# A change to a kernel

A Trainium2 kernel in Tile for eight cores. Each change is traced through the code before it is run; then its result is given, and at the end why.

## The inputs

From the reference program:

~~~python
D_MODEL = 1024
BATCH = 1
SEQ = 256
DEPTH = 2
N_MEM = 256
XA_HEADS = 4
XA_HEAD_DIM = D_MODEL // XA_HEADS
POOL_WINDOWS = (2, 4, 8, 16)
POOL_GROUP_DIM = D_MODEL // 8
POOL_WIDTH = len(POOL_WINDOWS) * POOL_GROUP_DIM
SSM_HEAD_DIM = 64
SSM_INNER = D_MODEL
SSM_HEADS = SSM_INNER // SSM_HEAD_DIM
SSM_GROUPS = 2
SSM_STATE = 128
SSM_CONV = 4
SSM_CHUNK = 128
SSM_GN = SSM_GROUPS * SSM_STATE
SSM_CONV_DIM = SSM_INNER + 2 * SSM_GN
AB_IN = POOL_WIDTH + SSM_INNER + SSM_CONV_DIM + SSM_HEADS
AB_OUT = POOL_WIDTH + SSM_INNER
CONF_DIM = D_MODEL
CONF_KERNEL = 31
SC_DIM = D_MODEL
SC_KERNEL = 3
CD_IN = 2 * CONF_DIM + 3 * SC_DIM
CD_OUT = CONF_DIM + SC_DIM
MLP_HIDDEN = 4 * D_MODEL
N_EVEN = (DEPTH + 1) // 2
N_ODD = DEPTH // 2
RMS_EPS = 1e-6
LN_EPS = 1e-5
kernel_name = 'hybrid_pool_ssd_conformer_shortconv'
~~~

The reference program's inputs, by name, type and shape, before any split over the cores:

~~~text
x: bfloat16 [1, 256, 1024]
mem: bfloat16 [1, 256, 1024]
norm_gains: bfloat16 [2, 6, 1024]
xa_wq: bfloat16 [2, 1024, 1024]
xa_wkv: bfloat16 [2, 1024, 2048]
xa_wo: bfloat16 [2, 1024, 1024]
mlp_w1: bfloat16 [2, 1024, 4096]
mlp_w2: bfloat16 [2, 4096, 1024]
ab_w_in: bfloat16 [1, 1024, 3088]
pool_w: bfloat16 [1, 4, 128, 128]
pool_scale: bfloat16 [1, 512]
ssm_conv_w: bfloat16 [1, 4, 1536]
ssm_conv_b: bfloat16 [1, 1536]
ssm_dt_bias: bfloat16 [1, 16]
ssm_a_log: bfloat16 [1, 16]
ssm_d: bfloat16 [1, 16]
ssm_norm: bfloat16 [1, 1024]
ab_w_out: bfloat16 [1, 1536, 1024]
cd_w_in: bfloat16 [1, 1024, 5120]
conf_dw_w: bfloat16 [1, 31, 1024]
conf_dw_b: bfloat16 [1, 1024]
conf_ln_g: bfloat16 [1, 1024]
conf_ln_b: bfloat16 [1, 1024]
sc_conv_w: bfloat16 [1, 3, 1024]
cd_w_out: bfloat16 [1, 2048, 1024]
~~~

## The kernel

This version passes the check below. Parts that the changes do not touch are left out, as marked.

~~~python
import numpy as np
import ml_dtypes
import concourse.bass as bass
from concourse import mybir
BF = mybir.dt.bfloat16
F32 = mybir.dt.float32
ACT = mybir.ActivationFunctionType
OP = mybir.AluOpType
AX = mybir.AxisListType
ALL = ("core_a", "core_b", "hbm")
PAIR = ("core_a", "core_b")
def input_shard_spec():
# ... lines 13 to 29 left out
def _constants():
# ... lines 31 to 37 left out
    banks = []
# ... lines 39 to 42 left out
def kernel(tc, ins, outs):
    nc = tc.nc
    groups = [list(range(8))]
# ... lines 46 to 48 left out
    half = pid % 2
# ... lines 50 to 53 left out
    V, S, T, G = nc.vector, nc.scalar, nc.tensor, nc.gpsimd
    Q = nc.sync
# ... lines 56 to 58 left out
        tc.tile_pool(name="ps", bufs=6, space=bass.MemoryType.PSUM) as psp,
        tc.tile_pool(name="pf", bufs=2, space=bass.MemoryType.PSUM) as pfp,
        tc.manual_schedule(),
    ):
        def st(shape, dt, name, tag=None):
            return sb.tile(shape, dt, name=name, tag=tag) if tag else sb.tile(shape, dt, name=name)
        def tmp(shape, dt, name):
            n = 4 if dt is F32 else 2
            for d in shape[1:]:
                n *= d
            return tmp_pool.tile(shape, dt, name=name, tag=f"tmp{n}", bufs=6 if n <= 512 else (8 if n <= 1024 else 2))
        def bank(dt=F32):
            return psp.tile([128, 512 if dt is F32 else 1024], dt, name="bank", tag="bank")
        def fbank(dt=F32):
            return pfp.tile([128, 512 if dt is F32 else 1024], dt, name="fbank", tag="fbank")
# ... lines 74 to 79 left out
        ident_t = st([128, 128], BF, "ident_t")
        ident = ident_t[:]
# ... lines 82 to 84 left out
        Q.dma_start(out=xt[0][:], in_=ins["x"][0, 0:128, :])
        S.dma_start(out=ident, in_=id_d[:, :])
        S.dma_start(out=gain_rows[:], in_=ins["norm_gains"][:, :, :].rearrange("l g (k p) -> (l g k) p", p=128))
        Q.dma_start(out=xt[1][:], in_=ins["x"][0, 128:256, :])
        S.dma_start(out=prow[0:48, :], in_=ins["ssm_conv_w"][0].rearrange("t (c p) -> (t c) p", p=128))
        S.dma_start(out=prow[48:60, :], in_=ins["ssm_conv_b"][0].rearrange("(c p) -> c p", p=128))
# ... lines 91 to 94 left out
        Q.dma_start(out=w_a[:, :, 0:64], in_=cols(win, pid * 64, 64))
        Q.dma_start(out=w_a[:, :, 64:66], in_=cols(win, pid * 2 + 3072, 2))
        for i, name in enumerate(("ssm_dt_bias", "ssm_a_log", "ssm_d")):
# ... lines 98 to 103 stand in the diff
            Q.dma_start(out=w_ab[i][:], in_=cols(win, starts[i], 128))
        cst = st([128, 8 * 128], BF, "cst")
        Q.dma_start(out=cst[:], in_=cst_d[:, :])
# ... lines 107 to 109 left out
        pool_m = st([128, 512], BF, "pool_m")
        Q.dma_start(out=pool_m[:], in_=pw_d[bass.ds(quad * 128, 128), :])
        pool_w = st([64, 128], BF, "pool_w")
        Q.dma_start(out=pool_w[:], in_=ins["pool_w"][0, 0])
        w_out = ins["ab_w_out"]
        wo_pool = st([128, 1024], BF, "wo_pool")
        Q.dma_start(out=wo_pool[:], in_=w_out[0, bass.ds(quad * 128, 128), :])
        wo_ssm = st([128, 1024], BF, "wo_ssm")
        Q.dma_start(out=wo_ssm[:], in_=w_out[0, bass.ds(pid * 128 + 512, 128), :])
        mem_t = [st([128, 1024], BF, f"mem{i}") for i in range(2)]
        for i in range(2):
# ... lines 121 to 136 stand in the diff
            if after is not None:
                d, a = t[0:1], after[0:1]
                while len(d.shape) > 2:
# ... lines 140 to 143 left out
        def load(t, src, after=None):
            gate(t, after)
            Q.dma_start(out=t[:], in_=src)
        def load_k(l, after=None):
            wk[l] = st([128, 8, 256], BF, f"wk{l}", "wk")
            load(wk[l], kv[l, :, bass.ds(quad * 256, 256)].rearrange("(k p) c -> p k c", p=128), after)
        def load_q(l, after=None):
            wq[l] = st([128, 8, 256], BF, f"wq{l}", "wq")
            load(wq[l], ins["xa_wq"][l].rearrange("(k p) c -> p k c", p=128), after)
        def load_v(l, after=None):
            wv[l] = st([128, 8, 256], BF, f"wv{l}", "wv")
            load(wv[l], kv[l, :, bass.ds(quad * 256 + 1024, 256)].rearrange("(k p) c -> p k c", p=128), after)
        def load_o(l, after=None):
            wo[l] = st([128, 2, 1024], BF, f"wo{l}", "wo")
            load(wo[l], ins["xa_wo"][l].rearrange("(k p) c -> p k c", p=128), after)
        def load_w1(l, after=None):
            w1[l] = st([128, 8, 512], BF, f"w1_{l}", "w1")
            load(w1[l], ins["mlp_w1"][l].rearrange("(k p) c -> p k c", p=128), after)
        def load_w2(l, i, after=None):
            w2[l, i] = st([128, 2, 1024], BF, f"w2_{l}{i}", f"w2_{i}")
            load(w2[l, i], ins["mlp_w2"][l, 256 * i : 256 * i + 256].rearrange("(k p) c -> p k c", p=128), after)
        def load_cd(i, after=None):
            w_cd[i] = st([128, 8, 128], BF, f"w_cd{i}")
            load(w_cd[i], cols(ins["cd_w_in"], pid * 128 + 1024 * i, 128), after)
        wo_cd = st([128, 2, 1024], BF, "wo_cd")
        def load_cdo(after=None):
            gate(wo_cd, after)
# ... lines 171 to 192 stand in the diff
                sem_no[0] += 1
# ... lines 194 to 200 stand in the diff
            def scatter(dst, src):
                if len(src.shape) == 4:
                    send(dst, src, rearrange="R P S C F -> S P R C F")
                else:
                    send(dst, src, rearrange="R P S F -> S P R F")
            def evac(e, out, in_):
                if e == "A":
                    S.copy(out, in_)
                else:
                    V.tensor_copy(out, in_)
            ones = st([128, 512], BF, "ones")
# ... lines 212 to 215 left out
            eps6, eps5 = eps[:, 0:1], eps[:, 1:2]
# ... lines 217 to 219 left out
            u_pool = st([128, 2, 64], BF, "u_pool")
            xdt = st([128, 640], BF, "xdt")
            G.memset(xdt[:], 0.0)
            vp = st([128, 286], BF, "vp")
# ... lines 224 to 233 left out
            def warm(n):
                for _ in range(n):
                    ps = fbank()
                    T.matmul(ps[:], ones[:, 0:128], ones[:], start=True, stop=True)
            def rsqrt(out, in_, scale, e):
                S.activation(out, in_, ACT.Ln, bias=e, scale=scale)
                S.activation(out, out, ACT.Exp, scale=-0.5)
            hT = st([128, 8, 256], BF, "hT")
            junk = [tmp([128, 1024], BF, f"junk{i}") for i in range(2)]
# ... lines 243 to 246 left out
            warm(8)
            pg = fbank(BF)
            T.transpose(pg[:, 0:96], gain_rows[:], ident_t[0:96, 0:96])
            gains = st([128, 96], F32, "gains")
# ... lines 251 to 256 stand in the diff
                i = (l * 6 + g) * 8
                return gains[:, i : i + 8]
            def gb(ap, n):
                return ap.unsqueeze(2).to_broadcast([128, ap.shape[1], n])
            V.tensor_copy(pall[:], pp[:, 0:62])
            pcol = st([128, 3, 5], F32, "pcol")
            pv = pall[:, 0:60].rearrange("p (t c) -> p c t", c=12)
            for i, c in enumerate((pid, grp + 8, grp + 10)):
# ... lines 265 to 270 stand in the diff
                G.tensor_tensor(
                    dgc[:, 4 * i : 4 * i + 4, :], ident.unsqueeze(1).to_broadcast([128, 4, 128]),
                    gb(pcol[:, i, 0:4], 128), OP.mult,
                )
            dcol = st([128, 1], F32, "dcol")
            for h in range(2):
                r = slice(64 * h, 64 * h + 64)
                G.tensor_copy(dcol[r, :], heads_b[r, 2, h : h + 1])
            dgd = st([128, 128], BF, "dgd")
            G.tensor_scalar(dgd[:], ident, dcol[:], None, OP.mult)
            pairs = [((0, 1), (0, 2)), ((0, 3), (0, 4)), ((0, 5), (1, 0)), ((1, 1), (1, 2)), ((1, 3), (1, 4))]
# ... lines 282 to 300 stand in the diff
            def project(ps, w):
                for k in range(8):
                    T.matmul(ps, w[:, k, :], hT[:, k, :], start=k == 0, stop=k == 7)
# ... lines 304 to 312 left out
            S.activation(e[:], e[:], ACT.Exp, scale=-1.0)
            S.activation(e[:], e[:], ACT.Ln, bias=1.0)
# ... lines 315 to 321 stand in the diff
            V.tensor_copy(dAb[:], dA[:].rearrange("p i h -> p (i h)").unsqueeze(2).to_broadcast([128, 4, 128]))
            xbc = [tmp([128, 256], BF, f"xbc{i}") for i in range(3)]
            def silu(out, ps, bh, name):
# ... lines 325 to 336 left out
            def conv(i):
                ps = bank()
                for k in range(4):
                    T.matmul(ps[:, 0:256], dgc[:, 4 * i + k, :], ups[i][:, k : k + 256], start=k == 0, stop=k == 3)
                silu(xbc[i][:], ps[:, 0:256], phb[:, i : i + 1], f"c{i}")
            in_proj(0, "V")
            in_proj(1, "V")
            cs_ps = bank()
            T.matmul(cs_ps[:, 0:2], tri3[:, 0:128], dA[:, 0, :], start=True, stop=True)
            T.matmul(cs_ps[:, 2:4], ones[:, 0:128], dA[:, 0, :], start=True, stop=False)
# ... lines 347 to 354 stand in the diff
                T.matmul(ps[:, 0:384], dAb[:, h, :], tri3, start=True, stop=False)
                T.matmul(ps[:, 128:384], dAb[:, 2 + h, :], tri2, start=False, stop=False)
                T.matmul(ps[:, 0:384], ident, neg3, start=False, stop=True)
# ... lines 358 to 364 stand in the diff
            for i in range(2):
                V.tensor_tensor(
                    xdt[:, 256 * i : 256 * i + 384].rearrange("p (h c) -> p h c", h=2)[:, :, 0:64],
# ... lines 368 to 413 stand in the diff
                T.matmul(y_ps[:, 128:256], xdt[:, 256 + 128 * h : 384 + 128 * h], M[h][:, 256:384], start=False, stop=False)
            T.matmul(y_ps[:, 0:256], dgd[:], xsT[:], start=False, stop=True)
# ... lines 416 to 439 stand in the diff
                    parts[nm] = st([128, 2, 256], BF, f"{nm}T{l}", f"{nm}T")
                ps = fbank()
# ... lines 442 to 444 left out
            def u_B(l, i, n, e):
                if i == 0 and n == 0:
                    Bt[l] = st([128, 2, 1024], BF, f"B{l}", "Bt")
                ps = fbank()
                for j in range(2):
                    T.matmul(ps[:], parts["v"][:, j, 128 * i : 128 * i + 128], wo[l][:, j, 512 * n : 512 * n + 512], start=j == 0, stop=j == 1)
                evac(e, Bt[l][:, i, 512 * n : 512 * n + 512], ps[:])
            def units(l):
                u = []
                for nm in "kv":
# ... lines 455 to 470 stand in the diff
            for k in range(8):
# ... lines 472 to 538 stand in the diff
                out = ag[b][1]
                if send_r:
                    rsqrt(r_src[:], ps[:, 0:32], 1.0 / 1024, eps6)
                    gather(r_dst, r_src)
                else:
                    v2 = tmp([128, 32], F32, "v2")
                    V.tensor_scalar(v2[:], ps[:, 0:32], 1.0 / 1024, 1e-6, OP.mult, OP.add)
# ... lines 546 to 601 stand in the diff
                s_ps = bank()
# ... lines 603 to 605 left out
                V.tensor_copy(rh[:], r_dst[:, :, bass.ds(half * 16, 16)])
                rc_ps = bank()
                T.matmul(rc_ps[:, 0:2], rh[:].rearrange("p r t -> p (r t)"), pm[:], start=True, stop=True)
# ... lines 609 to 629 stand in the diff
                        for c in range(2):
                            for i in range(2):
                                d = 128 * (4 * p + 2 * c2 + c)
# ... lines 633 to 635 left out
            def part_at(p):
# ... lines 637 to 643 left out
                return ps[:, 0:128].rearrange("p (c t) -> p c t", c=4)
# ... lines 645 to 662 stand in the diff
                    V.tensor_tensor(hid[:, f, :], r[:], r[:], OP.mult)
                src, dst = rs[b]
                def w(f):
                    return w2[l, f // 2][:, f % 2, :]
                acc = [bank() for _ in range(4)]
                for c in range(4):
                    for f in range(3):
                        T.matmul(acc[c][:, 0:256], w(f)[:, 128 * c : 128 * c + 128], hid[:, f, :], start=f == 0, stop=False)
                for c in range(4):
# ... lines 672 to 706 stand in the diff
            S.activation(tg[:], tg[:], ACT.Tanh, scale=0.5)
# ... lines 708 to 718 left out
            vb = tmp([128, 256], BF, "vb")
            vsq = tmp([128, 256], BF, "vsq")
            stat = fbank()
# ... lines 722 to 731 stand in the diff
                        T.matmul(ps_s[:, 0:256], dg3[:, k, :], cp[:, k : k + 256], start=k == 0, stop=k == 2)
# ... lines 733 to 738 left out
# ... lines 739 to 752 stand in the diff
            V.tensor_tensor(var[:], lt[:, 0:2], lt[:, 0:2], OP.mult)
            V.tensor_tensor(var[:], lt[:, 2:4], var[:], OP.subtract)
            V.tensor_scalar(var[:], var[:], 0.0, None, OP.max)
# ... lines 756 to 765 stand in the diff
            T.matmul(lb[:, 0:256], grow[:], dst4[:, 2:4, :].rearrange("p i t -> p (i t)"), start=False, stop=True)
            zh = tmp([128, 256], F32, "zh")
            V.tensor_tensor(zh[:], lr[:, 0:256], vbg[:], OP.mult)
            V.tensor_tensor(zh[:], zh[:], lb[:, 0:256], OP.add)
            tl = tmp([128, 256], F32, "tl")
# ... lines 771 to 777 stand in the diff
                    for c in range(2):
                        d = 128 * (4 * p + 2 * c2 + c)
                        T.matmul(ps[:, 256 * c : 256 * c + 256], wo_cd[:, 0, d : d + 128], cfo[:], start=False, stop=True, skip_group_check=True)
# ... lines 781 to 800 stand in the diff
~~~

## The check

Each version is built for the chip and then run in the instruction-level simulator with its race detector on. The run must end, and the outputs must be finite and agree with the reference within bounds. A version can fail by a data race, a semaphore race, a deadlock, NaN or inf, wrong values, a read of memory that it has not written, or a refusal by the build. The simulator fills memory that was never written with NaN and refuses most reads of bytes that still belong to an earlier tile. Tile gives a tile its slot at its first write; tiles of one tag take their slots in the order in which the code first writes them, while other ready work may be reordered; a deadlock over slots is found when the kernel is built. The race detector takes semaphore waits and drains, with what follows from them, as order. Queue order serves between TensorE's matmuls and transposes, except in the row-tile case below; on another engine it does not order a compute instruction's write after an earlier compute instruction's read, whatever the distance. It also counts as data races, when nothing orders them, two engines on one PSUM bank and 32-partition quadrant, reads included; two matmuls from different row tiles of one tiling mode into one bank and quadrant; and two Pool instructions in which different Q7 cores both read or both write the same 16 partitions, the cores being counted from each operand's start partition. A wait on an engine's compute instruction covers its earlier compute instructions. Most reads of SBUF or PSUM bytes last written under another tensor's name are refused, padding included.

## Change 1, to the kernel above

~~~diff
--- before.py
+++ after.py
@@ -98,6 +98,9 @@
             G.dma_start(out=heads_b[:, i, :], in_=ins[name][0:1, :].partition_broadcast(128))
         G.dma_start(out=prow[60:61, :], in_=ins["ssm_norm"][:, :])
         G.dma_start(out=prow[61:62, :], in_=ins["pool_scale"][:, :])
+        prow2 = st([34, 128], BF, "prow2")
+        G.dma_start(out=prow2[0:31, :], in_=ins["conf_dw_w"][0])
+        G.dma_start(out=prow2[31:34, :], in_=ins["sc_conv_w"][0])
         w_ab = [st([128, 8, 128], BF, f"w_ab{i}") for i in range(4)]
         starts = (pid * 128 + 1536, grp * 128 + 2560, grp * 128 + 2816, pid * 128 + 512)
         for i in range(2):
@@ -121,16 +124,15 @@
             Q.dma_start(out=mem_t[i][:], in_=ins["mem"][0, 128 * i : 128 * i + 128, :])
         xs_own = st([32, 1024], BF, "xs_own")
         Q.dma_start(out=xs_own[:], in_=ins["x"][0, bass.ds(pid * 32, 32), :])
-        prow2 = st([34, 128], BF, "prow2")
-        Q.dma_start(out=prow2[0:31, :], in_=ins["conf_dw_w"][0])
-        Q.dma_start(out=prow2[31:34, :], in_=ins["sc_conv_w"][0])
-        lnp = st([128, 3], BF, "lnp")
-        for i, name in enumerate(("conf_dw_b", "conf_ln_g", "conf_ln_b")):
+        lnp = st([128, 2], BF, "lnp")
+        for i, name in enumerate(("conf_ln_g", "conf_ln_b")):
             Q.dma_start(out=lnp[:, i : i + 1], in_=ins[name][0:1, :].rearrange("o p -> p o"))
         grow = st([128, 128], BF, "grow")
         Q.dma_start(out=grow[:], in_=ins["conf_ln_g"][0:1, :].partition_broadcast(128))
         brow = st([1, 128], BF, "brow")
         Q.dma_start(out=brow[:], in_=ins["conf_ln_b"][0:1, :])
+        dwb = st([1, 128], BF, "dwb")
+        Q.dma_start(out=dwb[:], in_=ins["conf_dw_b"][0:1, :])
         kv = ins["xa_wkv"]
         wk, wq, wv, wo, w1, w2, w_cd = {}, {}, {}, {}, {}, {}, {}
         def gate(t, after):
@@ -171,22 +173,27 @@
             for i in range(2):
                 Q.dma_start(out=wo_cd[:, i, :], in_=ins["cd_w_out"][0, bass.ds(pid * 128 + 1024 * i, 128), :])
         load_k(0)
-        load_v(0)
         def bufs(shape, name):
             return [st(shape, BF, f"{name}{p}") for p in range(2)]
-        rs = [(bufs([128, 8, 4, 32], f"rs{b}_src"), bufs([128, 8, 4, 32], f"rs{b}_dst")) for b in range(2)]
+        halves, thirds, lead = [(0, 4), (4, 8)], [(0, 4), (4, 6), (6, 8)], [(0, 2), (2, 8)]
+        def pieces(cut, shape, name):
+            return [st([shape[0], *shape[1:-2], b - a, shape[-1]], BF, f"{name}{a}") for a, b in cut]
+        rs_cut = [thirds, halves]
+        rs = [
+            (pieces(rs_cut[b], [128, 8, 0, 32], f"rs{b}_src"), pieces(rs_cut[b], [128, 8, 0, 32], f"rs{b}_dst"))
+            for b in range(2)
+        ]
         at_src, at_dst = bufs([128, 8, 4, 16], "at_src"), bufs([128, 8, 4, 16], "at_dst")
-        ag = [(bufs([128, 4, 32], f"h{b}_src"), bufs([128, 8, 4, 32], f"h{b}_dst")) for b in range(2)]
+        ag = [(pieces(lead, [128, 0, 32], f"h{b}_src"), pieces(lead, [128, 8, 0, 32], f"h{b}_dst")) for b in range(2)]
         ss_src = st([128, 8, 32], BF, "ss_src")
         ss_dst = st([128, 8, 32], BF, "ss_dst")
         ln_src = st([128, 4], F32, "ln_src")
         ln_dst = st([128, 8, 4], F32, "ln_dst")
         r_src = st([128, 32], F32, "r_src")
         r_dst = st([128, 8, 32], F32, "r_dst")
-        fin_src = st([128, 8, 32], BF, "fin_src")
-        fin_dst = st([128, 8, 8, 32], BF, "fin_dst")
-        received = [*rs[0][1], *rs[1][1], *at_dst, *ag[0][1], *ag[1][1], ss_dst, ln_dst, fin_dst, r_dst]
-        with tc.collective(replica_groups=groups, shared_outs=[r[:] for r in received], sems=32) as cc:
+        fin_src, fin_dst = bufs([64, 256], "fin_src"), bufs([64, 8, 256], "fin_dst")
+        received = [*rs[0][1], *rs[1][1], *at_dst, *ag[0][1], *ag[1][1], ss_dst, ln_dst, *fin_dst, r_dst]
+        with tc.collective(replica_groups=groups, shared_outs=[r[:] for r in received], sems=36) as cc:
             sem_no = [0]
             def send(dst, src, **kw):
                 sem = cc.sems[sem_no[0]]
@@ -194,7 +201,7 @@
                 inc = cc.remote_dma_broadcast_einops(dst[:], src[:], remote_sem=sem, **kw)
                 cc.wait_inc(sem, inc, acquire=[dst[:]])
             def gather(dst, src):
-                if len(src.shape) == 3:
+                if len(dst.shape) == 4:
                     send(dst, src, repeat="R P C F -> S P R C F")
                 else:
                     send(dst, src, repeat="R P F -> S P R F")
@@ -251,6 +258,8 @@
             pp = fbank(BF)
             T.transpose(pp[:, 0:62], prow[:], ident_t[0:62, 0:62])
             pall = st([128, 62], F32, "pall")
+            p2 = bank(BF)
+            T.transpose(p2[:, 0:34], prow2[:], ident_t[0:34, 0:34])
             V.tensor_scalar(junk[0][:], xt[0][:], ssq[0][:], None, OP.mult)
             V.tensor_copy(gains[:], pg[:, 0:96])
             def gain(l, g):
@@ -265,6 +274,7 @@
                 V.tensor_copy(pcol[:, i : i + 1, :], pv[:, bass.ds(c, 1), :])
             phb = st([128, 3], F32, "phb")
             V.tensor_scalar(phb[:].unsqueeze(2), pcol[:, :, 4:5], 0.5, None, OP.mult)
+            pc2 = st([128, 34], F32, "pc2")
             V.tensor_scalar(junk[1][:], xt[1][:], ssq[1][:], None, OP.mult)
             dgc = st([128, 12, 128], BF, "dgc")
             for i in range(3):
@@ -282,19 +292,25 @@
             gprod = st([128, 40], F32, "gprod")
             for i, (a, b) in enumerate(pairs):
                 G.tensor_tensor(gprod[:, 8 * i : 8 * i + 8], gain(*a), gain(*b), OP.mult)
-            G.tensor_scalar(wo_ssm[:], wo_ssm[:], pall[:, 60:61], None, OP.mult)
+            dg31 = st([128, 31, 128], BF, "dg31")
+            dg3 = st([128, 3, 128], BF, "dg3")
+            def dg_part(i):
+                if i == 0:
+                    G.tensor_tensor(dg3[:], ident.unsqueeze(1).to_broadcast([128, 3, 128]), gb(pc2[:, 31:34], 128), OP.mult)
+                a, b = 8 * i, min(8 * i + 8, 31)
+                G.tensor_tensor(dg31[:, a:b, :], ident.unsqueeze(1).to_broadcast([128, b - a, 128]), gb(pc2[:, a:b], 128), OP.mult)
             a_pos = st([128, 2], F32, "a_pos")
             for i in range(2):
-                pb = bank(BF)
+                pb, pe = bank(BF), bank(BF)
                 for k in range(8):
-                    T.transpose(pb[:, 128 * k : 128 * k + 128], junk[i][:, 128 * k : 128 * k + 128], ident)
+                    T.transpose((pb if k < 5 else pe)[:, 128 * k : 128 * k + 128], junk[i][:, 128 * k : 128 * k + 128], ident)
                 V.tensor_tensor(
                     hT[:, 0:5, 128 * i : 128 * i + 128],
                     pb[:, 0:640].rearrange("p (k t) -> p k t", k=5),
                     gb(gain(0, 0)[:, 0:5], 128), OP.mult,
                 )
                 for k in range(5, 8):
-                    S.mul(hT[:, k, 128 * i : 128 * i + 128], pb[:, 128 * k : 128 * k + 128], gain(0, 0)[:, k : k + 1])
+                    S.mul(hT[:, k, 128 * i : 128 * i + 128], pe[:, 128 * k : 128 * k + 128], gain(0, 0)[:, k : k + 1])
                 if i == 0:
                     warm(2)
             S.activation(a_pos[:], heads_b[:, 1, :], ACT.Exp)
@@ -315,7 +331,12 @@
             tanh_table()
             for i in range(2):
                 V.tensor_copy(u_pool[:, i, :], pa[i][:, 0:64])
+            V.tensor_copy(pc2[:], p2[:, 0:34])
             V.scalar_tensor_tensor(dtf, dtf, 0.0, e[:], OP.max, OP.add)
+            V.tensor_scalar(pc2[:, 0:31], pc2[:, 0:31], 0.5, None, OP.mult)
+            dg_part(0)
+            G.tensor_scalar(wo_ssm[:], wo_ssm[:], pall[:, 60:61], None, OP.mult)
+            dg_part(1)
             dA = st([128, 2, 2], BF, "dA")
             V.scalar_tensor_tensor(dA[:], dt[:], -1.0, a_pos[:].unsqueeze(1).to_broadcast([128, 2, 2]), OP.mult, OP.mult)
             dAb = st([128, 4, 128], BF, "dAb")
@@ -347,8 +368,6 @@
             T.matmul(cs_ps[:, 2:4], tri3[:, 0:128], dA[:, 1, :], start=False, stop=True)
             ncs = st([128, 4], F32, "ncs")
             V.tensor_scalar(ncs[:], cs_ps[:, 0:4], -1.0, None, OP.mult)
-            conv(0)
-            conv(1)
             E = [tmp([128, 384], BF, f"E{h}") for h in range(2)]
             for h in range(2):
                 ps = bank()
@@ -358,7 +377,17 @@
                 S.activation(E[h][:, 0:256], ps[:, 0:256], ACT.Exp, bias=ncs[:, h : h + 1])
                 S.activation(E[h][:, 256:384], ps[:, 256:384], ACT.Exp, bias=ncs[:, 2 + h : 3 + h])
             xsT, bT, cT = xbc
+            conv(0)
             in_proj(2, "V")
+            conv(1)
+            ps = fbank()
+            T.matmul(ps[0:64, 0:256], u_pool[:, 0, :], pool_m[:, 0:256], start=True, stop=False)
+            T.matmul(ps[0:64, 0:256], u_pool[:, 1, :], pool_m[:, 256:512], start=False, stop=True)
+            pooled = tmp([64, 256], BF, "pooled")
+            V.tensor_copy(pooled[:], ps[0:64, 0:256])
+            conv(2)
+            z_ps = bank()
+            project(z_ps[:, 0:256], w_ab[3])
             pb = bank(BF)
             for i in range(2):
                 T.transpose(pb[:, 128 * i : 128 * i + 128], xsT[:, 128 * i : 128 * i + 128], ident)
@@ -368,46 +397,36 @@
                     pb[:, 128 * i : 128 * i + 128].rearrange("p (h c) -> p h c", h=2),
                     gb(dt[:, i, :], 64), OP.mult,
                 )
-            conv(2)
-            z_ps = bank()
-            project(z_ps[:, 0:256], w_ab[3])
-            zg = tmp([128, 256], F32, "zg")
-            silu(zg[:], z_ps[:, 0:256], None, "z")
-            ps = bank()
-            T.matmul(ps[0:64, 0:256], u_pool[:, 0, :], pool_m[:, 0:256], start=True, stop=False)
-            T.matmul(ps[0:64, 0:256], u_pool[:, 1, :], pool_m[:, 256:512], start=False, stop=True)
-            pooled = tmp([64, 256], BF, "pooled")
-            V.tensor_copy(pooled[:], ps[0:64, 0:256])
+            ps = fbank()
+            T.matmul(ps[:, 0:256], pool_w[:], pooled[:], start=True, stop=True)
+            pool_o = tmp([128, 256], BF, "pool_o")
+            V.tensor_scalar(pool_o[:], ps[:, 0:256], pall[:, 61:62], None, OP.mult)
             g_ps = bank()
             T.matmul(g_ps[:, 0:256], bT[:, 0:128], cT[:], start=True, stop=True)
             T.matmul(g_ps[:, 256:384], bT[:, 128:256], cT[:, 128:256], start=True, stop=True)
-            ps = bank()
-            T.matmul(ps[:, 0:256], pool_w[:], pooled[:], start=True, stop=True)
-            pool_o = tmp([128, 256], BF, "pool_o")
-            S.mul(pool_o[:], ps[:, 0:256], pall[:, 61:62])
+            zg = tmp([128, 256], F32, "zg")
+            silu(zg[:], z_ps[:, 0:256], None, "z")
             log_table()
             M = []
             for h in range(2):
                 m = tmp([128, 384], BF, f"M{h}")
                 V.tensor_tensor(m[:], g_ps[:, 0:384], E[h][:], OP.mult)
                 M.append(m)
-            def out_proj(src, parts, p, engines="AV"):
-                for c2 in range(2):
+            def out_proj(buf, i, parts, engines="AV", rounds=None):
+                a, b = rs_cut[buf][i]
+                src, dst = rs[buf][0][i], rs[buf][1][i]
+                for c in range(a, b):
                     ps = bank()
-                    for c in range(2):
-                        for j, (w, mv) in enumerate(parts):
-                            d = (4 * p + 2 * c2 + c) * 128
-                            T.matmul(
-                                ps[:, 256 * c : 256 * c + 256], w[:, d : d + 128], mv,
-                                start=j == 0, stop=j == len(parts) - 1,
-                            )
-                    evac(
-                        engines[c2],
-                        src[:, :, 2 * c2 : 2 * c2 + 2, :],
-                        ps[:].rearrange("p (c s t) -> p s c t", c=2, s=8),
-                    )
-            out_proj(rs[0][0][0], [(wo_pool, pool_o[:])], 0, "AA")
-            scatter(rs[0][1][0], rs[0][0][0])
+                    for j, (w, mv) in enumerate(parts):
+                        T.matmul(ps[:, 0:256], w[:, 128 * c : 128 * c + 128], mv, start=j == 0, stop=j == len(parts) - 1)
+                    evac(engines[c % len(engines)], src[:, :, c - a, :], ps[:, 0:256].rearrange("p (s t) -> p s t", s=8))
+                scatter(dst, src)
+            memT = st([128, 8, 256], BF, "memT")
+            def u_mem(i, e):
+                pb = fbank(BF)
+                for k in range(8):
+                    T.transpose(pb[:, 128 * k : 128 * k + 128], mem_t[i][:, 128 * k : 128 * k + 128], ident)
+                evac(e, memT[:, :, 128 * i : 128 * i + 128], pb[:].rearrange("p (k t) -> p k t", k=8))
             y_ps = bank()
             for h in range(2):
                 T.matmul(y_ps[:, 0:256], xdt[:, 128 * h : 128 * h + 128], M[h][:, 0:256], start=h == 0, stop=False)
@@ -416,24 +435,21 @@
             yg = tmp([128, 256], BF, "yg")
             V.tensor_tensor(yg[:], y_ps[:, 0:256], zg[:], OP.mult)
             ysq = tmp([128, 256], BF, "ysq")
+            out_proj(0, 0, [(wo_pool, pool_o[:])], "A")
             S.activation(ysq[:], yg[:], ACT.Square)
-            out_proj(rs[0][0][1], [(wo_pool, pool_o[:])], 1, "AA")
-            scatter(rs[0][1][1], rs[0][0][1])
             ss_ps = fbank()
             T.matmul(ss_ps[:, 0:256], ones[:, 0:128], ysq[:], start=True, stop=True)
             V.tensor_copy(ss_src[:], ss_ps[:, 0:256].rearrange("p (s t) -> p s t", s=8))
             scatter(ss_dst, ss_src)
-            for p in range(2):
-                out_proj(rs[1][0][p], [(wo_ssm, yg[:])], p)
-                scatter(rs[1][1][p], rs[1][0][p])
-            memT = st([128, 8, 256], BF, "memT")
+            out_proj(1, 0, [(wo_ssm, yg[:])])
+            out_proj(1, 1, [(wo_ssm, yg[:])])
+            out_proj(0, 1, [(wo_pool, pool_o[:])])
+            out_proj(0, 2, [(wo_pool, pool_o[:])])
+            u_mem(0, "A")
+            u_mem(1, "V")
+            dg_part(2)
             Bt = {}
             parts = {}
-            def u_mem(i, e):
-                pb = fbank(BF)
-                for k in range(8):
-                    T.transpose(pb[:, 128 * k : 128 * k + 128], mem_t[i][:, 128 * k : 128 * k + 128], ident)
-                evac(e, memT[:, :, 128 * i : 128 * i + 128], pb[:].rearrange("p (k t) -> p k t", k=8))
             def u_kv(l, nm, j, e):
                 w = wk[l] if nm == "k" else wv[l]
                 if j == 0:
@@ -455,16 +471,15 @@
                     for j in range(2):
                         u.append(lambda e, nm=nm, j=j: u_kv(l, nm, j, e))
                 for i in range(4):
-                    u.append(lambda e, i=i: u_B(l, i // 2, i % 2, e))
+                    u.append(lambda e, i=i: u_B(l, i % 2, i // 2, e))
                 return u
-            queue = [lambda e, i=i: u_mem(i, e) for i in range(2)] + units(0)
+            queue = units(0)
             def fill(engines):
                 for e in engines:
                     if e == "w":
                         warm(1)
                     else:
                         queue.pop(0)(e)
-            fill("AV")
             x = st([128, 8, 32], F32, "x")
             x2 = st([128, 8, 32], F32, "x2")
             pb = bank(BF)
@@ -472,67 +487,52 @@
                 T.transpose(pb[:, 32 * k : 32 * k + 32], xs_own[:, 128 * k : 128 * k + 128], ident_t[0:32, 0:32])
             V.tensor_copy(x[:].rearrange("p k t -> p (k t)"), pb[:, 0:256])
             V.tensor_tensor(x2[:], x[:], gb(gain(0, 2), 32), OP.mult)
-            p2 = fbank(BF)
-            T.transpose(p2[:, 0:34], prow2[:], ident_t[0:34, 0:34])
-            pc2 = st([128, 34], F32, "pc2")
-            cdc = st([128, 3], F32, "cdc")
-            dg31 = st([128, 31, 128], BF, "dg31")
-            dg3 = st([128, 3, 128], BF, "dg3")
-            def dg_part(i):
-                if i == 0:
-                    G.tensor_scalar(grow[:], grow[:], 0.5, None, OP.mult)
-                    G.tensor_scalar(brow[:], brow[:], 0.5, None, OP.mult)
-                    G.tensor_tensor(dg3[:], ident.unsqueeze(1).to_broadcast([128, 3, 128]), gb(pc2[:, 31:34], 128), OP.mult)
-                a, b = 8 * i, min(8 * i + 8, 31)
-                G.tensor_tensor(dg31[:, a:b, :], ident.unsqueeze(1).to_broadcast([128, b - a, 128]), gb(pc2[:, a:b], 128), OP.mult)
             def bc(r, n):
                 return r.unsqueeze(1).to_broadcast([128, n, 32])
             def fold(ps, dst, n=8):
                 for r in range(n):
                     T.matmul(ps, ident, dst[:, r, :, :], start=r == 0, stop=r == n - 1)
-            def chunks(p):
-                return slice(4 * p, 4 * p + 4)
-            def norm_stage(part, stage, b, row=None, pre=(0, 0), post=(), send_r=True, x2_next=None):
+            def norm_stage(part, cut, stage, b, row=None, pre=(0, 0, 0), post=(), send_r=True, x2_next=None):
                 last = stage == 5
                 g = pairs[stage][0] if not last else (1, 5)
+                gg = gain(*g) if last else gprod[:, 8 * stage : 8 * stage + 8]
                 sq = tmp([128, 8, 32], BF, "sq")
                 mG = tmp([128, 8, 32], F32, "mG")
-                ps = bank()
+                ps = fbank()
                 if row is not None:
                     T.matmul(ps[:, 0:32], ones32[:], row, start=True, stop=False)
                 ms = []
-                for p in range(2):
-                    m = part(p)
+                for i, (lo, hi) in enumerate(cut):
+                    m = part(i)
                     ms.append(m)
-                    warm(pre[p])
-                for p in range(2):
-                    c = chunks(p)
-                    S.activation(sq[:, c], ms[p], ACT.Square)
-                    gg = gain(*g) if last else gprod[:, 8 * stage : 8 * stage + 8]
-                    V.tensor_tensor(mG[:, c], ms[p], gb(gg[:, c], 32), OP.mult)
-                    for k in range(4 * p, 4 * p + 4):
-                        T.matmul(ps[:, 0:32], ones[:, 0:128], sq[:, k, :], start=row is None and k == 0, stop=k == 7)
+                    S.activation(sq[:, lo:hi], m, ACT.Square)
+                    V.tensor_tensor(mG[:, lo:hi], m, gb(gg[:, lo:hi], 32), OP.mult)
+                    if pre[i]:
+                        warm1(pre[i])
+                for k in range(8):
+                    T.matmul(ps[:, 0:32], ones[:, 0:128], sq[:, k, :], start=row is None and k == 0, stop=k == 7)
                 r1 = tmp([128, 32], F32, "r1")
                 rsqrt(r1[:], ps[:, 0:32], 1.0 / 1024, eps6 if row is None else 0.0)
-                for p in range(2):
-                    V.tensor_tensor(mG[:, chunks(p)], mG[:, chunks(p)], bc(r1[:], 4), OP.mult)
                 if last:
                     xo = tmp([128, 8, 32], BF, "xo")
-                    for p in range(2):
-                        V.tensor_tensor(xo[:, chunks(p)], x[:, chunks(p)], mG[:, chunks(p)], OP.add)
+                    for lo, hi in halves:
+                        V.tensor_tensor(mG[:, lo:hi], mG[:, lo:hi], bc(r1[:], hi - lo), OP.mult)
+                    for lo, hi in halves:
+                        V.tensor_tensor(xo[:, lo:hi], x[:, lo:hi], mG[:, lo:hi], OP.add)
                     return xo
-                for p in range(2):
-                    V.tensor_tensor(ag[b][0][p][:], mG[:, chunks(p)], x2[:, chunks(p)], OP.add)
-                    gather(ag[b][1][p], ag[b][0][p])
+                for i, (lo, hi) in enumerate(lead):
+                    V.tensor_tensor(mG[:, lo:hi], mG[:, lo:hi], bc(r1[:], hi - lo), OP.mult)
+                    V.tensor_tensor(ag[b][0][i][:], mG[:, lo:hi], x2[:, lo:hi], OP.add)
+                    gather(ag[b][1][i], ag[b][0][i])
                 mg = tmp([128, 8, 32], F32, "mg")
-                for p in range(2):
-                    V.tensor_tensor(mg[:, chunks(p)], ms[p], gb(gain(*g)[:, chunks(p)], 32), OP.mult)
+                for m, (lo, hi) in zip(ms, cut):
+                    V.tensor_tensor(mg[:, lo:hi], m, gb(gain(*g)[:, lo:hi], 32), OP.mult)
+                if post:
+                    fill(post[0])
                 V.tensor_tensor(mg[:], mg[:], bc(r1[:], 8), OP.mult)
                 V.tensor_tensor(x[:], x[:], mg[:], OP.add)
                 sx = tmp([128, 8, 32], BF, "sx")
                 S.activation(sx[:], x[:], ACT.Square)
-                for f in post[:1]:
-                    fill(f)
                 ps = bank()
                 for k in range(8):
                     T.matmul(ps[:, 0:32], ones[:, 0:128], sx[:, k, :], start=k == 0, stop=k == 7)
@@ -546,56 +546,62 @@
                     e8 = tmp([128, 32], F32, "e8")
                     V.scalar_tensor_tensor(e8[:], v2[:], 8e-6, v2[:], OP.mult, OP.mult)
                     out = (*out, e8[:])
-                V.tensor_tensor(x2[:], x[:], gb(gain(*x2_next), 32), OP.mult) if x2_next else None
                 for f in post[1:]:
                     fill(f)
+                if x2_next:
+                    V.tensor_tensor(x2[:], x[:], gb(gain(*x2_next), 32), OP.mult)
                 return out
+            def warm1(n):
+                for _ in range(n):
+                    ps = bank()
+                    T.matmul(ps[:], ones[:, 0:128], ones[:], start=True, stop=True)
+            def at(h, k):
+                return h[0][:, :, k, :] if k < 2 else h[1][:, :, k - 2, :]
             fill("A")
             m0p = tmp([128, 8, 32], F32, "m0p")
-            for p in range(2):
+            for i, (lo, hi) in enumerate(thirds):
                 ps = bank()
-                fold(ps[:, 0:128], rs[0][1][p])
-                V.tensor_copy(m0p[:, chunks(p), :], ps[:, 0:128].rearrange("p (c t) -> p c t", c=4))
-            ps = bank()
-            for g in range(2):
-                for r in range(4):
-                    T.matmul(ps[:, 32 * g : 32 * g + 32], ident, ss_dst[:, 4 * g + r, :], start=r == 0, stop=r == 3)
-            rg = tmp([128, 2, 32], F32, "rg")
-            rsqrt(rg[:].rearrange("p g t -> p (g t)"), ps[:, 0:64], 1.0 / 512, eps6)
+                fold(ps[:, 0 : 32 * (hi - lo)], rs[0][1][i])
+                V.tensor_copy(m0p[:, lo:hi, :], ps[:, 0 : 32 * (hi - lo)].rearrange("p (c t) -> p c t", t=32))
+                if i == 0:
+                    ps = bank()
+                    for g in range(2):
+                        for r in range(4):
+                            T.matmul(ps[:, 32 * g : 32 * g + 32], ident, ss_dst[:, 4 * g + r, :], start=r == 0, stop=r == 3)
+                    rg = tmp([128, 2, 32], F32, "rg")
+                    rsqrt(rg[:].rearrange("p g t -> p (g t)"), ps[:, 0:64], 1.0 / 512, eps6)
+                    g0 = [bank() for _ in range(2)]
+                    t0 = [tmp([128, 2, 4, 32], F32, f"t0{p}") for p in range(2)]
+                    for p in range(2):
+                        for g in range(2):
+                            fold(g0[p][:, 128 * g : 128 * g + 128], rs[1][1][p][:, 4 * g : 4 * g + 4], 4)
+                        V.tensor_tensor(
+                            t0[p][:], g0[p][:, 0:256].rearrange("p (g c t) -> p g c t", g=2, c=4),
+                            rg[:].unsqueeze(2).to_broadcast([128, 2, 4, 32]), OP.mult,
+                        )
             m0 = tmp([128, 8, 32], F32, "m0")
-            g0 = [bank() for _ in range(2)]
-            t0 = [tmp([128, 2, 4, 32], F32, f"t0{p}") for p in range(2)]
-            for p in range(2):
-                for g in range(2):
-                    fold(g0[p][:, 128 * g : 128 * g + 128], rs[1][1][p][:, 4 * g : 4 * g + 4], 4)
-                V.tensor_tensor(
-                    t0[p][:], g0[p][:, 0:256].rearrange("p (g c t) -> p g c t", g=2, c=4),
-                    rg[:].unsqueeze(2).to_broadcast([128, 2, 4, 32]), OP.mult,
-                )
-            for p in range(2):
-                V.tensor_tensor(m0[:, chunks(p)], t0[p][:, 0], m0p[:, chunks(p), :], OP.add)
-            for p in range(2):
-                V.tensor_tensor(m0[:, chunks(p)], m0[:, chunks(p)], t0[p][:, 1], OP.add)
+            for i, (lo, hi) in enumerate(halves):
+                V.tensor_tensor(m0[:, lo:hi], t0[i][:, 0], t0[i][:, 1], OP.add)
+            for i, (lo, hi) in enumerate(halves):
+                V.tensor_tensor(m0[:, lo:hi], m0[:, lo:hi], m0p[:, lo:hi, :], OP.add)
             load_q(0, rs[1][1][1])
-            load_o(0)
-            h = norm_stage(lambda p: m0[:, chunks(p)], 0, 0, pre=(0, 3), post=("AV", "A"), x2_next=(0, 4))
-            V.tensor_copy(pc2[:], p2[:, 0:34])
-            V.tensor_scalar(pc2[:, 0:31], pc2[:, 0:31], 0.5, None, OP.mult)
-            V.tensor_copy(cdc[:], lnp[:])
-            V.tensor_scalar(cdc[:, 1:3], cdc[:, 1:3], 0.5, None, OP.mult)
-            load_w1(0, h[1])
-            load_w2(0, 0)
+            load_v(0)
+            h = norm_stage(lambda i: m0[:, 4 * i : 4 * i + 4], halves, 0, 0, pre=(0, 2, 0), post=("A", "AA"), x2_next=(0, 4))
+            cdc = st([128, 2], F32, "cdc")
+            V.tensor_scalar(cdc[:], lnp[:], 0.5, None, OP.mult)
+            load_o(0, h[1])
+            load_w1(0)
             def attention(l, h, mid):
                 kT = parts["k"]
                 q_ps = [bank() for _ in range(2)]
                 qT = tmp([128, 2, 128], BF, "qT")
-                for p in range(2):
+                for i, (lo, hi) in enumerate(lead):
                     for j in range(2):
-                        for k in range(4):
+                        for k in range(lo, hi):
                             T.matmul(
-                                q_ps[j][:, 0:128], wq[l][:, 4 * p + k, 128 * j : 128 * j + 128],
-                                h[p][:, :, k, bass.ds(half * 16, 16)],
-                                start=p + k == 0, stop=p == 1 and k == 3,
+                                q_ps[j][:, 0:128], wq[l][:, k, 128 * j : 128 * j + 128],
+                                h[i][:, :, k - lo, bass.ds(half * 16, 16)],
+                                start=k == 0, stop=k == 7,
                             )
                 for j in range(2):
                     evac("AV"[j], qT[:, j, :], q_ps[j][:, 0:128])
@@ -609,21 +615,21 @@
                 mx = tmp([128, 1], F32, "mx")
                 V.reduce_max(mx[:], s_ps[:, 0:256], axis=AX.X)
                 rc = tmp([128, 2], F32, "rc")
-                V.tensor_copy(rc[:], rc_ps[:, 0:2])
+                S.copy(rc[:], rc_ps[:, 0:2])
                 V.tensor_tensor(mx[:], mx[:], rc[:, 1:2], OP.mult)
                 pr = tmp([128, 256], BF, "pr")
                 sm = tmp([128, 1], F32, "sm")
                 S.activation(pr[:], s_ps[:, 0:256], ACT.Exp, bias=mx[:], scale=rc[:, 0:1], accum_out=sm[:])
                 V.reciprocal(sm[:], sm[:])
                 V.tensor_scalar(pr[:], pr[:], sm[:], None, OP.mult)
-                fill(mid)
-                B = Bt[l]
+                fill(mid[0])
                 pb = bank(BF)
                 pT = tmp([128, 256], BF, "pT")
                 for i in range(2):
                     T.transpose(pb[:, 128 * i : 128 * i + 128], pr[:, 128 * i : 128 * i + 128], ident)
                 V.tensor_copy(pT[:], pb[:, 0:256])
-                warm(1)
+                fill(mid[1])
+                B = Bt[l]
                 for p in range(2):
                     for c2 in range(2):
                         ps = bank()
@@ -645,18 +651,19 @@
             def part_rs(b):
                 def part(p):
                     ps = bank()
-                    fold(ps[:, 0:128], rs[b][1][p])
-                    return ps[:, 0:128].rearrange("p (c t) -> p c t", c=4)
+                    lo, hi = rs_cut[b][p]
+                    fold(ps[:, 0 : 32 * (hi - lo)], rs[b][1][p])
+                    return ps[:, 0 : 32 * (hi - lo)].rearrange("p (c t) -> p c t", t=32)
                 return part
             def mlp(l, h, b):
                 hid = st([128, 4, 256], BF, f"hid{l}", "hid")
                 banks = [bank() for _ in range(4)]
                 for f in range(4):
-                    for k in range(4):
-                        T.matmul(banks[f][:, 0:256], w1[l][:, k, 128 * f : 128 * f + 128], h[0][:, :, k, :], start=k == 0, stop=False)
+                    for k in range(2):
+                        T.matmul(banks[f][:, 0:256], w1[l][:, k, 128 * f : 128 * f + 128], at(h, k), start=k == 0, stop=False)
                 for f in range(4):
-                    for k in range(4):
-                        T.matmul(banks[f][:, 0:256], w1[l][:, 4 + k, 128 * f : 128 * f + 128], h[1][:, :, k, :], start=False, stop=k == 3)
+                    for k in range(2, 8):
+                        T.matmul(banks[f][:, 0:256], w1[l][:, k, 128 * f : 128 * f + 128], at(h, k), start=False, stop=k == 7)
                     ps = banks[f][:, 0:256]
                     r = tmp([128, 256], F32, "relu")
                     S.activation(r[:], ps, ACT.Relu)
@@ -672,35 +679,36 @@
                     T.matmul(acc[c][:, 0:256], w(3)[:, 128 * c : 128 * c + 128], hid[:, 3, :], start=False, stop=True)
                     evac("AV"[c % 2], src[0][:, :, c, :], acc[c][:, 0:256].rearrange("p (s t) -> p s t", s=8))
                 scatter(dst[0], src[0])
-                out_proj(src[1], [(w(f), hid[:, f, :]) for f in range(4)], 1)
-                scatter(dst[1], src[1])
-            attention(0, h, "VAVA")
+                for i in (1, 2):
+                    out_proj(b, i, [(w(f), hid[:, f, :]) for f in range(4)])
+            attention(0, h, ("AA", "AV"))
             queue.extend(units(1))
-            dg_part(0)
-            load_w2(0, 1, at_dst[1])
+            dg_part(3)
+            G.tensor_scalar(grow[:], grow[:], 0.5, None, OP.mult)
+            G.tensor_scalar(brow[:], brow[:], 0.5, None, OP.mult)
+            load_w2(0, 0, at_dst[1])
             load_cd(1)
             warm(5)
-            h = norm_stage(part_at, 1, 1, pre=(0, 2), post=("ww", "wwwww"), send_r=False, x2_next=(1, 0))
-            dg_part(1)
-            for n, i in enumerate((0, 3, 4, 2)):
-                load_cd(i, h[1] if n == 0 else None)
-            dg_part(2)
+            h = norm_stage(part_at, halves, 1, 1, pre=(1, 3, 0), post=("www", "wwwwww"), send_r=False, x2_next=(1, 0))
+            load_w2(0, 1, h[1])
+            for i in (0, 3, 4):
+                load_cd(i)
             mlp(0, h, 0)
-            load_k(1, rs[0][1][1])
-            load_v(1)
+            load_cd(2, rs[0][1][1])
+            load_k(1)
             warm(5)
-            h = norm_stage(part_rs(0), 2, 0, row=h[2], pre=(0, 2), post=("ww", "AV"), x2_next=(1, 2))
-            dg_part(3)
+            h = norm_stage(part_rs(0), thirds, 2, 0, row=h[2], pre=(2, 1, 2), post=("www", "wwww"), x2_next=(1, 2))
             tanh_table()
-            load_q(1, h[1])
+            load_v(1, h[1])
+            load_q(1)
             load_o(1)
             load_cdo()
             load_w1(1)
             bk = {i: bank() for i in (1, 0, 3, 4, 2)}
-            for p in range(2):
+            for lo, hi in lead:
                 for i in (1, 0, 3, 4, 2):
-                    for k in range(4):
-                        T.matmul(bk[i][:, 0:256], w_cd[i][:, 4 * p + k, :], h[p][:, :, k, :], start=p + k == 0, stop=p == 1 and k == 3)
+                    for k in range(lo, hi):
+                        T.matmul(bk[i][:, 0:256], w_cd[i][:, k, :], at(h, k), start=k == 0, stop=k == 7)
             rr = r_dst[:].rearrange("p r t -> p (r t)")
             tg = tmp([128, 256], F32, "tg")
             V.tensor_tensor(tg[:], bk[1][:, 0:256], rr, OP.mult)
@@ -722,10 +730,11 @@
             for i in range(2):
                 cv = bank()
                 sl = slice(128 * i, 128 * i + 128)
+                T.matmul(cv[:, 0:128], dwb[:], ones[0:1, 0:128], start=True, stop=False)
                 for k in range(31):
-                    T.matmul(cv[:, 0:128], dg31[:, k, :], vp[:, 128 * i + k : 128 * i + k + 128], start=k == 0, stop=k == 30)
-                S.activation(vsq[:, sl], cv[:, 0:128], ACT.Square, bias=cdc[:, 0:1])
-                V.tensor_scalar(vb[:, sl], cv[:, 0:128], cdc[:, 0:1], None, OP.add)
+                    T.matmul(cv[:, 0:128], dg31[:, k, :], vp[:, 128 * i + k : 128 * i + k + 128], start=False, stop=k == 30)
+                S.activation(vsq[:, sl], cv[:, 0:128], ACT.Square)
+                V.tensor_copy(vb[:, sl], cv[:, 0:128])
                 if i == 0:
                     ps_s = bank()
                     for k in range(3):
@@ -739,14 +748,12 @@
             V.tensor_copy(ln_src[:], stat[:, 0:4])
             gather(ln_dst, ln_src)
             vbg = tmp([128, 256], F32, "vbg")
-            V.tensor_scalar(vbg[:], vb[:], cdc[:, 1:2], None, OP.mult)
+            V.tensor_scalar(vbg[:], vb[:], cdc[:, 0:1], None, OP.mult)
             src, dst = rs[1]
             acc = [bank() for _ in range(4)]
             for c in range(8):
                 T.matmul(acc[c // 2][:, 256 * (c % 2) : 256 * (c % 2) + 256], wo_cd[:, 1, 128 * c : 128 * c + 128], sco[:], start=c % 2 == 0, stop=False, skip_group_check=True)
-            fill("A")
             load_w2(1, 0, ln_dst)
-            load_w2(1, 1)
             lt = tmp([128, 4], F32, "lt")
             V.tensor_reduce(lt[:], ln_dst[:].rearrange("p r f -> p f r"), axis=AX.X, op=OP.add)
             var = tmp([128, 2], F32, "var")
@@ -756,10 +763,14 @@
             st4 = tmp([128, 4], F32, "st4")
             rsqrt(st4[:, 0:2], var[:], 1.0, eps5)
             tanh_table()
-            V.scalar_tensor_tensor(st4[:, 2:4], lt[:, 0:2], -1.0, st4[:, 0:2], OP.mult, OP.mult)
+            fill("AA")
             dst4 = tmp([128, 4, 128], BF, "dst4")
-            for i in range(4):
+            for i in range(2):
                 V.tensor_scalar(dst4[:, i, :], ident, st4[:, i : i + 1], None, OP.mult)
+            nmu = tmp([128, 2], F32, "nmu")
+            V.tensor_scalar(nmu[:], lt[:, 0:2], -1.0, None, OP.mult)
+            for i in range(2):
+                V.tensor_scalar(dst4[:, 2 + i, :], dst4[:, i, :], nmu[:, i : i + 1], None, OP.mult)
             lr, lb = bank(), bank()
             T.matmul(lr[:, 0:256], ones[:, 0:128], dst4[:, 0:2, :].rearrange("p i t -> p (i t)"), start=True, stop=True)
             T.matmul(lb[:, 0:256], brow[:], ones[0:1, 0:256], start=True, stop=False)
@@ -771,7 +782,7 @@
             S.activation(tl[:], zh[:], ACT.Tanh)
             cfo = tmp([128, 256], BF, "cfo")
             V.scalar_tensor_tensor(cfo[:], tl[:], 1.0, zh[:], OP.add, OP.mult)
-            warm(4)
+            fill("A")
             for p in range(2):
                 for c2 in range(2):
                     ps = acc[2 * p + c2]
@@ -781,20 +792,23 @@
                     evac("AV"[c2], src[p][:, :, 2 * c2 : 2 * c2 + 2, :], ps[:].rearrange("p (c s t) -> p s c t", c=2, s=8))
                 scatter(dst[p], src[p])
             log_table()
-            fill("A")
-            h = norm_stage(part_rs(1), 3, 1, pre=(0, 2), post=("ww", "AVA"), x2_next=(1, 4))
-            attention(1, h, "Vww")
+            fill("Aw")
+            h = norm_stage(part_rs(1), halves, 3, 1, pre=(1, 2, 0), post=("ww", "AV"), x2_next=(1, 4))
+            load_w2(1, 1, h[1])
+            attention(1, h, ("AA", "w"))
             warm(5)
-            h = norm_stage(part_at, 4, 0, pre=(0, 2), post=("ww", "wwwww"), send_r=False)
+            h = norm_stage(part_at, halves, 4, 0, pre=(1, 3, 0), post=("www", "wwwwww"), send_r=False)
             mlp(1, h, 0)
             warm(5)
-            xo = norm_stage(part_rs(0), 5, 0, row=h[2], pre=(0, 2))
-            pb = bank(BF)
-            for q in range(4):
-                for c in range(2):
-                    T.transpose(pb[32 * q : 32 * q + 32, 128 * c : 128 * c + 128], xo[:, 2 * q + c, :], ident)
-            V.tensor_copy(fin_src[:].rearrange("p k t -> p (k t)"), pb[:, 0:256])
-            gather(fin_dst, fin_src)
+            xo = norm_stage(part_rs(0), thirds, 5, 0, row=h[2], pre=(2, 1, 2))
             o = outs[0][0].rearrange("(r t) (q c) -> q t r c", t=32, q=4)
-            for q in range(4):
-                (nc.sync, nc.scalar)[q % 2].dma_start(out=o[q], in_=fin_dst[32 * q : 32 * q + 32].rearrange("p r k t -> p r (k t)"))
+            for i in range(2):
+                pb = bank(BF)
+                for q in range(2):
+                    for c in range(2):
+                        T.transpose(pb[32 * q : 32 * q + 32, 128 * c : 128 * c + 128], xo[:, 4 * i + 2 * q + c, :], ident)
+                evac("VA"[i], fin_src[i][:], pb[0:64, 0:256])
+                gather(fin_dst[i], fin_src[i])
+            for i in range(2):
+                for q in range(2):
+                    (nc.sync, nc.scalar)[q].dma_start(out=o[2 * i + q], in_=fin_dst[i][32 * q : 32 * q + 32])
~~~

### Trace

1. Hunks in order.
- prow2 moves to the G queue. lnp shrinks to 2 columns. dwb [1,128] is new.
- load_v(0) moves later. rs becomes thirds (rs0) and halves (rs1). ag becomes `lead` (2+6). fin becomes two [64,256]/[64,8,256] pairs. sems go 32→36.
- gather tests `len(dst.shape) == 4`.
- p2 moves to tag "bank". pc2, dg31, dg3 and dg_part move earlier. pb splits into pb/pe.
- conv, pool, z and silu are reordered. out_proj takes a piece index and scatters. u_mem leaves the queue.
- norm_stage takes `cut`; ps goes to fbank; warm1 uses bank. The m0 section is reordered.
- Attention, mlp and cd index through lead. Loads and fills are reordered.
- Conv bias becomes a matmul. nmu replaces part of st4. The tail is split in two.

2. Shapes. `pieces(thirds, [128,8,0,32])` gives [128,8,4,32], [128,8,2,32], [128,8,2,32]. For ag src `[128,0,32]`, `shape[1:-2]` is empty, so the tiles are [128,2,32] and [128,6,32]; dst is [128,8,2,32] and [128,8,6,32]. Gather on ag: dst has 4 dims, so the "R P C F" form. fin, ln and r have 3-dim dst and take "R P F". Scatter of rs has a 4-dim src; ss has 3. Names end in 0, 4, 6 or 0, 2, so none repeat.

3. Are 36 semaphores enough? Start: rs0 3, rs1 2, ss 1 = 6. Norm 0: 2 plus r = 9. Attention 0: 11. Norm 1: 13. mlp 0: 3 = 16. Norm 2: 2 plus r = 19. ln: 20. rs1: 22. Norm 3: 25. Attention 1: 27. Norm 4: 29. mlp 1: 32. fin: 34. The last index is 33, inside 36, and each send has its own semaphore.

4. Can a peer overwrite a receive buffer too early? ag[0] is written in norms 0, 2 and 4. A peer reaches norm 2's gather only after all three rs0 pieces of mlp 0 from every core, and each core sends those after its attention 0 read ag[0]. rs0 is rewritten in mlp 1, after norm 4's gather from all, long after norm 2's folds. rs1 is rewritten after the ln gather. Gate reads: `load_o(0, h[1])` reads ag[0][1], and wo[0] feeds Bt, which precedes the at sends. `load_v(1, h[1])` feeds Bt[1] before attention 1's sends, which precede norm 4. `load_cd(2, rs[0][1][1])` feeds bk[2] well before mlp 1. Each reader lies upstream of the send that licenses the next write.

5. p2 in tag "bank", 6 slots. It is written before the pb/pe loop and read at `V.tensor_copy(pc2[:], p2[:, 0:34])`, behind `V.tensor_copy(u_pool[:, i, :], pa[i][:, 0:64])`. Suspicion: do pb, pe, pb, pe and pa[0..1] run out of slots while p2 is held? The lines that make pa are left out. Slots come from the free pool, so p2 costs one of six; pb is released by V.tensor_tensor and pe by S.mul, neither of which needs p2. Five slots are enough for pa after that. A strictly rotating slot choice would put a second pa on p2's slot, but that is not how slots are described. No cycle on the printed lines.

6. pc2 order: copy [128,34], then `V.tensor_scalar(pc2[:, 0:31], ..., 0.5`, then dg_part(0). Columns 31:34 stay unscaled for dg3, as before. dg_part runs 0, 1, 2 and 3 (24:31), all before the cv matmuls. G reads only SBUF here. wo_ssm is scaled on G after dg_part(0), before out_proj(1,·). grow and brow are halved after attention 0, before lb; both start at partition 0.

7. Startup order. conv(0) and conv(1) follow in_proj(0) and (1); conv(2) follows in_proj(2); z_ps is projected before silu z; xsT is written before its transposes. tmp512 (6 buffers) first writes: xbc0, xbc1, pooled, xbc2, pool_o, yg, ysq. The seventh, ysq, needs one free; pooled is done after the pool_w matmul, and xbc1 and xbc2 after g_ps. pool_o lives to out_proj(0,2), which needs no new tmp512. That closes it.

8. out_proj: buf 0, i=1 runs c=4,5 and writes src[:,:,0..1,:]; i=2 runs c=6,7. i=0 with "A": c%1=0. In mlp, acc covers c=0..3 into src[0], exactly thirds[0], and out_proj(b,1) and (b,2) cover the rest. The cd tail writes rs1 in halves, which keeps 2*c2 valid.

9. m0 section. Sends go rs0₀, ss, rs1₀, rs1₁, rs0₁, rs0₂; folds run rs0₀, ss, rs1, rs0₁, rs0₂. Banks: fold, ss, g0 two, fold, fold = 6, each with a V or S reader. t0, m0p and m0 sum the same three terms.

10. norm_stage. In norm 2, ms holds three banks until the mg loop; warm1 banks have no reader and the sx sum needs one, so 4 of 6. ps sits in fbank; warms and fills from post come after rsqrt has read it. k=0..7 accumulate once, start only at k=0 without row. r1 and mG slices match `lead` and ag src. h[2] is still e8, since ag has two pieces.

11. Consumers. `at(h,k)`: k=1 → h[0][...,1], k=2 → h[1][...,0], k=7 → h[1][...,5]. q_ps uses k-lo the same way, with start at 0 and stop at 7.

12. Queue. units(0): k0; k1, v0, v1 in norm 0; four B in attention. That is 8, and load_v(0) precedes v0. The first u_B is (0,0), which allocates Bt; `B = Bt[l]` follows both fills. units(1): "AA" k0, k1; "A" v0; "Aw" v1; "AV" and "AA" four B: 8. load_k(1), load_v(1) and load_o(1) come earlier.

13. LayerNorm. dwb is K=1 at partition 0, matching ones[0:1]; the rank-one product adds the bias per channel, start=True, then 31 taps with start=False. The lb group already mixes a K=1 matmul with a K=128 one in the same bank. cdc[:,0:1] is now half ln_g; column 1 has no printed reader. dst4[2+i] = ident·rstd·(−mean): the same value with one more bf16 rounding. st4 columns 2:4 are unwritten and unread. Banks: acc 4 plus lr, lb = 6; fills use fbank.

14. Tail. Block 2i+q takes xo chunks 4i+2q+c; pb rows 0:64 are fully written before evac; o[2i+q] is [32,8,256], as is fin_dst[i][32q:32q+32]. Transposes land at partitions 0 and 32, legal column tiles. Space grows 512+4096 B for fin; a rough sum of printed tiles is about 160 KiB, far from 208, though the pools' buffer counts are left out.

15. No fault follows from the printed lines. The riskiest new access is the long-held p2 bank; free-pool slots and the pb/pe readers close it. Left-out pa lines and the 64-partition gather leave some doubt. The forecast is a pass.

Verdict before the run: it passes the check (chance of passing: 75 in 100).

### Result

The version passed the check.

## Why change 1 passed

A near version read memory that it had not written, or went out of bounds:

~~~text
concourse.bass_interp.WorkerFailure: Worker process crashed during simulation: 1 (exit code 1), 2 (exit code 1), 3 (exit code 1), 4 (exit code 1), 5 (exit code 1), 6 (exit code 1), 7 (exit code 1), 8 (exit code 1)
Worker 1 raised RuntimeError: Attempt to read data for sbuf tensor pc2_279 (id: 85) accessed memory that's uninitialized
(The other workers' errors are in this exception's `raised`, and on stderr.)
~~~

From that version to this one:

~~~diff
--- before.py
+++ after.py
@@ -300,7 +300,4 @@
                 a, b = 8 * i, min(8 * i + 8, 31)
                 G.tensor_tensor(dg31[:, a:b, :], ident.unsqueeze(1).to_broadcast([128, b - a, 128]), gb(pc2[:, a:b], 128), OP.mult)
-            dg_part(0)
-            G.tensor_scalar(wo_ssm[:], wo_ssm[:], pall[:, 60:61], None, OP.mult)
-            dg_part(1)
             a_pos = st([128, 2], F32, "a_pos")
             for i in range(2):
@@ -338,4 +335,7 @@
             V.scalar_tensor_tensor(dtf, dtf, 0.0, e[:], OP.max, OP.add)
             V.tensor_scalar(pc2[:, 0:31], pc2[:, 0:31], 0.5, None, OP.mult)
+            dg_part(0)
+            G.tensor_scalar(wo_ssm[:], wo_ssm[:], pall[:, 60:61], None, OP.mult)
+            dg_part(1)
             dA = st([128, 2, 2], BF, "dA")
             V.scalar_tensor_tensor(dA[:], dt[:], -1.0, a_pos[:].unsqueeze(1).to_broadcast([128, 2, 2]), OP.mult, OP.mult)
~~~

The break that the near run shows is in `pc2`. Change 1 allocates it early, but its bytes are first written by `V.tensor_copy(pc2[:], p2[:, 0:34])`, placed after the `u_pool` copies. Every `dg_part` call reads it on Pool through `gb(pc2[:, a:b], 128)`, and the first call also reads `pc2[:, 31:34]` for `dg3`.

Here `dg_part(0)` and `dg_part(1)` stand after both that copy and `V.tensor_scalar(pc2[:, 0:31], pc2[:, 0:31], 0.5, None, OP.mult)`. The dependency tracker therefore sees a write followed by a read and makes Pool wait for Vector. The unscaled columns 31:34 feed `dg3`; the halved columns 0:31 feed `dg31`.

The near version made the same two calls directly below the definition of `dg_part`, ahead of the only copy into `pc2`. No earlier write existed to wait for, so Pool read unwritten bytes: "sbuf tensor pc2_279 ... accessed memory that's uninitialized". Moving three lines is the whole difference. The `wo_ssm` scaling that moved with them reads `pall`, already written in either place.

The rule comes from the message and the check: a tile must be written, earlier in the code, before it is read. Tile orders accesses as they are traced and supplies no missing write.

On a chip. No chip run of this version is shown, and a pass in the simulator leaves that open.

The trace in hindsight. The forecast was right. Step 6 decided it: it put the copy, then the halving, then `dg_part(0)`, and kept 31:34 unscaled. The last step instead named the "long-held p2 bank" as riskiest; the near run shows the order of writing `pc2` was the more fragile point.

Recounted: 34 sends against 36 semaphores; eight units in each queue; and xbc0, xbc1, pooled, xbc2, pool_o, yg, ysq make seven.

Step 5 rested partly on left-out lines that make `pa`, and step 14's space sum on unprinted buffer counts. The pass settles both doubts for the build, and the 64-partition gather for the simulator.

To carry over. When a change hoists a tile and a helper that reads it, find the tile's first write and check that every call of the helper, not its definition, comes after that write and any in-place scaling.
